# A change to a kernel

A Trainium2 kernel in raw Bass. Each change is traced through the code before it is run; then its result is given, and at the end why.

## The inputs

From the reference program:

~~~python
D_MODEL = 1024
BATCH = 1
SEQ = 512
DEPTH = 1
N_META = 16
BLOCK_Q = 128
EPS = 1e-6
NEG_INF = -1e30
SSM_WIDTH = D_MODEL // 2
SSM_GROUP = 16
SSM_GROUPS = SSM_WIDTH // SSM_GROUP
SSM_STATE = 64
DT_MIN = 1e-3
DT_MAX = 1e-1
ATT_HEADS = 4
QK_DIM = 64
V_DIM = 2 * QK_DIM
ATT_WIDTH = ATT_HEADS * V_DIM
QK_COLS = ATT_HEADS * 2 * QK_DIM
IN_COLS = SSM_WIDTH + 2 * QK_COLS + ATT_WIDTH + 2 * D_MODEL
SPLITS = (SSM_WIDTH,
          SSM_WIDTH + QK_COLS,
          SSM_WIDTH + 2 * QK_COLS,
          SSM_WIDTH + 2 * QK_COLS + ATT_WIDTH,
          SSM_WIDTH + 2 * QK_COLS + ATT_WIDTH + D_MODEL)
D_FF = ((8 * D_MODEL // 3 + 127) // 128) * 128
CONV_W = 3
DEPTH_2 = 2
CHUNK = 64
D_MIX = D_MODEL
GROUP_W = D_MIX // 4
NORM_EPS = 1e-6
MASK_VALUE = -1e30
GATE_FLOOR = 1e-20
A_KERNEL = 31
B_HEADS = 4
B_DK = GROUP_W // B_HEADS
B_DV = GROUP_W // B_HEADS
C_HEADS = 4
C_HEADDIM = GROUP_W // C_HEADS
C_GROUPS = 2
C_STATE = 128
C_CONV = 4
D_HEADS = 4
D_Q_RANK = 256
def setup_inputs(seed=0):
    out = dict(first_inputs(seed))
    for name, value in second_inputs(seed + 1).items():
        if name != "x":
            out[name + "_2"] = value
    return out
def setup_inputs(seed=0):
    import zlib
    import numpy as np
    out = dict(_drawn_inputs(seed))
    spreads = {}
    factors = {'ssm_a_re': 8.0,
     'ssm_a_im': 2.803,
     'ssm_log_dt': 2.808,
     'ssm_b_re': 3.942,
     'ssm_b_im': 3.935,
     'ssm_c_re': 3.981,
     'ssm_c_im': 3.941,
     'ssm_glu_b': 8.0,
     'q_norm_g': 4.218,
     'k_norm_g': 4.335,
     'subln_g': 3.981,
     'conv_b': 6.959,
     'post_norm_g_2': 3.042,
     'a_dw_b_2': 4.817,
     'a_ln_g_2': 8.0,
     'a_ln_b_2': 8.0,
     'a_pw_b_2': 5.95,
     'b_norm_g_2': 6.365,
     'c_norm_g_2': 3.848,
     'd_qa_g_2': 8.0,
     'd_kva_g_2': 8.0}
    for name, (base, spread) in spreads.items():
        noise = np.random.default_rng([zlib.crc32(name.encode()), seed]).standard_normal(out[name].shape)
        drawn = base * np.exp(spread * noise) if base else spread * noise
        out[name] = jnp.asarray(drawn.astype(out[name].dtype))
    for name, factor in factors.items():
        out[name] = (out[name] * factor).astype(out[name].dtype)
    return out
~~~

## The kernel

This version passes the check below. Parts that the changes do not touch are left out, as marked.

~~~python
from contextlib import ExitStack
import numpy as np
import concourse.bass as bass
from concourse import mybir
F32 = mybir.dt.float32
I32 = mybir.dt.int32
ACT = mybir.ActivationFunctionType
ALU = mybir.AluOpType
AX = mybir.AxisListType
P = 128
D = 1024
KD = D // P
NMETA = 16
SEQ = 512
T = SEQ + NMETA
H = T // 2
WSLOTS = 4
# ... lines 18 to 49 left out
BANK = {name: i % 4 for i, name in enumerate(PHASE1)}
# ... lines 51 to 74 left out
class Tally:
    def __init__(self, who, eng, sems):
        self.who, self.eng, self.sems, self.base = who, eng, sems, {}
    def __call__(self, name, add=1):
        self.base[name] = self.base.get(name, 0) + add
        return self.now(name)
    def now(self, name):
        return self.sems[name], self.base.get(name, 0)
def build(nc, a, out):
    with ExitStack() as ctx:
        def sb(name, shape, dt=F32):
            return ctx.enter_context(nc.sbuf_tensor(name, shape, dt))
        SEMS = {}
# ... lines 88 to 90 left out
        PS = [ctx.enter_context(nc.psum_tensor(f"PS{p}", [P, 2, 512], F32)) for p in range(4)]
# ... lines 92 to 96 left out
        for p in range(4):
            sem(f"act_full{p}")
            sem(f"dve_full{p}")
            sem(f"free{p}")
        for k in range(KD):
            sem(f"x_in{k}")
# ... lines 103 to 115 left out
        ring = sb("ring", [P, WSLOTS, 1024])
        X = sb("X", [P, KD, T])
        HN = sb("HN", [P, KD, T])
        R = sb("R", [P, T])
# ... lines 120 to 124 left out
        def c(name, lo=0, n=None, rows=P):
            s, e = CC[name]
            return cst[0:rows, s + lo:e if n is None else s + lo + n]
        def v1(name, k=0, n=1):
            return par1[:, V1[name][0] + k:V1[name][0] + k + n]
# ... lines 130 to 160 left out
        gate_room = PJ[:].rearrange("p a b -> p (a b)")[:, 12 * T:28 * T]
# ... lines 162 to 166 left out
        RT = X
        at[0] = 0
        SX = cut(3 * 2 * T, 3, 2, T)
        WC = cut(2 * T, 2, T)
# ... lines 171 to 177 left out
        epsc = sb("epsc", [P, 4])
        junk = sb("junk", [P, 8])
        at[0] = 0
        JK2 = cut(T)
        at[0] = 0
        TH = cut(4 * T, 4, T)
# ... lines 184 to 215 left out
        HNf = HN[:].rearrange("p a b -> p (a b)")
        XK = X[:, :, NMETA:T]
# ... lines 218 to 255 left out
        KRR = R[:, 0:SEQ]
        AC4 = R[0:4, 0:SEQ]
# ... lines 258 to 263 left out
        HNY = HN[:, :, 0:SEQ]
# ... lines 265 to 267 left out
        KHT = PJ2[:, 8:10, :].rearrange("p a b -> p (a b)")[:, 0:768].rearrange("p (t c) -> p t c", t=3)
        CK = PJ2[:, 17, :]
        CQ = PJ2[:, 18:20, :]
        WD = PJ2[:, 17:19, :].rearrange("p a b -> p (a b)").rearrange("p (a b c) -> p a b c", a=2, b=4)
        BT = PJ2[:, 17:19, :].rearrange("p a b -> p (a b)").rearrange("p (t c) -> p t c", t=4)
        QR = PJ2[:, 20:24, :]
# ... lines 274 to 279 stand in the diff
            return PS[p][:].rearrange("p a b -> p (a b)")
        def halves(p, rows=P):
            return PS[p][0:rows, :, 0:H]
        def two(ap):
            return ap.rearrange("p (a b) -> p a b", a=2)
        block = ctx.enter_context(nc.Block())
        @block.sync
        def _(sp):
            n = Tally("sp", sp, SEMS)
# ... lines 289 to 306 stand in the diff
                load(k)
            sp.wait_ge(SEMS["qk_n"], 1)
            for t in range(KD):
                sp.dma_start(X[:, t, :], a["xT"][t]).then_inc(SEMS["x_again"], 16)
            for k in range(34, a["wst"].shape[0]):
                load(k)
            for h, q in enumerate(HF):
                for t in range(KD):
                    sp.wait_ge(SEMS["x2"], (LAYERS - 1) * 2 * KD + h * KD + t + 1)
                    sp.dma_start(out[t][:, q], XK[:, t, q]).then_inc(SEMS["out_done"], 16)
            sp.wait_ge(SEMS["out_done"], 2 * 16 * KD)
        @block.tensor
        def _(pe):
            n = Tally("pe", pe, SEMS)
            mm = nc.tensor.matmul
            for p in range(4):
                n.base[f"free{p}"] = 1
            def put(p, counted=True):
                pe.wait_ge(*n.now(f"free{p}"))
                if counted:
                    n.base[f"free{p}"] = n.base.get(f"free{p}", 0) + 1
            def slot(k):
# ... lines 329 to 358 stand in the diff
                            freed(ins, (k - 1) % 4)
                ins.then_inc(SEMS[f"act_full{p}"], 1)
            def sumsq(name):
                p = BANK[name]
                pe.wait_ge(*n("qk_sq"))
                put(p)
                for h in range(2):
                    ins = mm(PS[p][:, h, 0:H], c("pair64"), R[:, h * H:h * H + H], start=True, stop=True)
                ins.then_inc(SEMS[f"act_full{p}"], 1)
            def cols132(p, i):
                return PS[p][:, i // 2, (i % 2) * NB4:(i % 2) * NB4 + NB4]
            def s5_out(a):
                p = BANK[f"y{a}"]
                pe.wait_ge(*n("s5_s"))
                put(p)
                for i in range(4):
                    k = 4 * i + a
                    mm(cols132(p, i), TOEP[:, k, :], SU[:, a, i, :], start=True, stop=False)
# ... lines 377 to 384 stand in the diff
                sumsq(f"nq{j - 1}")
            proj(8, BANK["k0"])
            sumsq("nq3")
            pe.wait_ge(*n("bb_raw"))
            pe.wait_ge(*n("bb"))
            for g in range(4):
                p = BANK[f"tr{g}"]
                put(p)
                for x in range(8):
                    ins = nc.tensor.transpose(ps(p)[:, x * P:x * P + P], BB[:, g // 2, 8 * (g % 2) + x, :], c("ident"))
                ins.then_inc(SEMS[f"act_full{p}"], 1)
            pe.wait_ge(SEMS["s5_in"], 16)
            pe.wait_ge(*n("cc"))
            p = BANK["km"]
            put(p)
            for x in range(4):
                for r in range(2):
                    for q in range(4):
                        o = PS[p][32 * q:32 * q + 32, x // 2, (x % 2) * P:(x % 2) * P + P]
                        ins = mm(o, RAW[:, r, 4 * x + q, :], S5C[:, r, 4 * x + q, 0:P], start=(r == 0), stop=(r == 1))
            ins.then_inc(SEMS[f"act_full{p}"], 1)
            proj(9, BANK["k1"])
            sumsq("nk0")
            pe.wait_ge(*n("s5_bt"))
            for a_ in range(4):
                for r in range(2):
                    p = BANK[f"x{a_}{'ri'[r]}"]
                    put(p)
                    for i in range(4):
                        ins = mm(cols132(p, i), SBT[:, r, 4 * i + a_, :], SU[:, a_, i, :], start=True, stop=True)
                    ins.then_inc(SEMS[f"act_full{p}"], 1)
            proj(10, BANK["k2"])
# ... lines 417 to 419 left out
            proj(11, BANK["k3"])
            sumsq("nk2")
            put(0)
            put(1)
            over = {(0, 1): 3, (4, 1): 0, (4, 2): 1, (KD - 1, 2): 2}
            def meta(b0):
                for q in range(4):
                    b = b0 + q
                    ins = mm(PS[0][32 * q:32 * q + 32, 0, :], HN[:, b, 0:32], ring[:, b // 2, (b % 2) * 512:(b % 2) * 512 + 512],
# ... lines 429 to 431 left out
            for b in range(KD):
                if b % 2 == 0:
                    slot(b // 2)
                if b == KD - 1:
                    meta(4)
                for t in range(1, 5):
                    q0 = TILES[t][0]
                    if (b, t) == (0, 4):
                        put(2)
                    ins = mm(PS[t // 2][:, t % 2, :], HN[:, b, q0:q0 + P],
                             ring[:, b // 2, (b % 2) * 512:(b % 2) * 512 + 512], start=(b == 0), stop=(b == KD - 1))
                    if (b, t) in over:
                        freed(ins, over[b, t])
                    elif b == KD - 1 and t in (1, 3, 4):
                        ins.then_inc(SEMS[f"act_full{t // 2}"], 1)
# ... lines 447 to 454 left out
            mm(PS[2][0:NMETA, 1, :], c("fold"), V[:, 0, :], start=True, stop=True).then_inc(SEMS["v_part"], 1)
            proj(16, 0)
            proj(17, 1)
            def gate_half(k, h):
                if h == 0:
                    slot(k % 4)
                pe.wait_ge(*n.now(f"g_free{h}"))
                n(f"g_free{h}")
                for b in range(KD):
                    ins = mm(PS[h][:, 1, 0:H], ring[:, k % 4, b * P:b * P + P], HN[:, b, h * H:h * H + H],
                             start=(b == 0), stop=(b == KD - 1))
                    if h == 0 and b == 0:
                        freed(ins, (k - 1) % 4)
                ins.then_inc(SEMS["g_full"], 1)
            def score(head, t):
# ... lines 470 to 473 left out
                main = [PS[2 + j][0:rows, 0, 0:min(keys, 512)] for j in range(2)]
                far = [PS[2][0:rows, 1, 16 * j:16 * j + 16] for j in range(2)]
                put(2)
# ... lines 477 to 481 left out
                put(3)
# ... lines 483 to 486 left out
            def turn(t):
                q0, rows = TILES[t]
                pe.wait_ge(*n("w_comb"))
                put(0, False)
                for b in range(t + 1):
                    k0 = TILES[b][0]
                    o = PS[0][:, 0, (b - 1) * P:(b - 1) * P + rows] if b else PS[3][:, 1, 0:rows]
                    ins = nc.tensor.transpose(o, WC[0:rows, t % 2, k0:k0 + P], c("ident", 0, rows, rows))
                ins.then_inc(SEMS["act_full0"], 1)
            def weigh(h, t):
                q0, rows = TILES[t]
                pe.wait_ge(*n("wt_ready"))
                put(1)
                for b in range(t + 1):
                    ins = mm(PS[1][0:rows, 0, 0:P], WT[:, b, 0:rows], V[:, b, bass.ds(h * P, P)],
# ... lines 502 to 542 left out
            for m in range(4):
# ... lines 544 to 553 left out
                ins.then_inc(SEMS[f"act_full{m}"], 1)
            pe.wait_ge(*n("o_norm"))
            for h in range(HEADS):
# ... lines 557 to 560 left out
                ins.then_inc(SEMS[f"act_full{h}"], 1)
# ... lines 562 to 598 left out
            def product(i, x):
# ... lines 600 to 622 left out
                for b in range(4):
                    if i == WO and x in (0, 1, 4):
                        pe.wait_ge(SEMS["hn_ready"], hn0 + {0: 1, 1: 5, 4: 9}[x] + b)
# ... lines 626 to 629 left out
            def half_sum(h):
                at = AT["n", h]
                bank_free(at)
                pe.wait_ge(*n("sq_sum"))
                pe.wait_ge(SEMS["sq_ready"], n.base["sq_ready"] - (4 if h == 0 else 0))
                for k in range(6 - h, KD):
                    ins = mm(PS[at % 8 // 2][:, at % 2, 0:257], c("ones"), HN[:, k, half[h]], start=(k == 6 - h), stop=(k == KD - 1))
                ins.then_inc(SEMS["act_full0"], 1)
# ... lines 638 to 703 left out
            for l in range(LAYERS):
# ... lines 705 to 719 left out
                def d_sums():
# ... lines 721 to 726 left out
                    mm(bank(3), c("ones"), SQD[:, 2, :], start=True, stop=True).then_inc(SEMS["ba3"], 1)
# ... lines 728 to 918 left out
                def c_sums():
                    pe.wait_ge(*n("c_tok"))
                    for g in range(2):
                        take(4 + g)
                        mm(bank(4 + g), c("ones"), SQC[:, g, :], start=True, stop=True).then_inc(SEMS[f"ba{4 + g}"], 1)
                def head(j, h, lo=0, hi=KD, first=False):
# ... lines 925 to 928 left out
                    for x in range(lo, hi):
                        if j == 0:
                            pe.wait_ge(*n("hn_ready"))
# ... lines 932 to 936 left out
                def first_sum(h):
                    take(3)
                    pe.wait_ge(*n("sq_sum") if h == 0 else n.now("sq_sum"))
                    for k in range(5, KD):
                        if k > 5:
                            pe.wait_ge(SEMS["sq_ready"], n.base["sq_ready"] + 8 + 2 * h)
# ... lines 943 to 1058 left out
                for i in range(4):
                    j = NPROJ + i
                    slot(j % WSLOTS)
                    take(j % 2)
                    for x, src in enumerate((24, 25, 26, 27, 20, 21, 22, 23)):
# ... lines 1064 to 1066 left out
                        ins = mm(bank(j % 2), ring[:, j % WSLOTS, b * P:b * P + P], PJ2[:, src, :], start=(x == 0), stop=(x == KD - 1))
                        if x == 0:
                            freed(ins, (j - 1) % WSLOTS)
                    ins.then_inc(SEMS[f"ba{j % 2}"], 1)
                def tail(i, h, lo=0, hi=KD):
                    j = NPROJ + i
                    if lo == 0:
                        if h == 0:
                            slot(j % WSLOTS)
                        take(j % 2)
                    for x, src in enumerate((24, 25, 26, 27, 20, 21, 22, 23)):
# ... lines 1078 to 1080 left out
                        ins = mm(bank(j % 2)[:, 0:256], ring[:, j % WSLOTS, b * P:b * P + P], PJ2[:, src, HF[h]],
                                 start=(x == 0), stop=(x == KD - 1))
                        if x == 0 and (i == 4) == (h == 0):
                            freed(ins, (j - 1) % WSLOTS)
                    if hi == KD:
                        ins.then_inc(SEMS[f"ba{j % 2}"], 1)
                def post_sum(h):
                    take(2)
                    pe.wait_ge(*n("y_sum"))
                    mm(bank(2)[:, 0:256], c("ones"), PJ2[:, KD - 2, HF[h]], start=True, stop=False)
                    pe.wait_ge(*n("y_sq", KD if h == 0 else 4))
                    mm(bank(2)[:, 0:256], c("ones"), PJ2[:, KD - 1, HF[h]], start=False, stop=True).then_inc(SEMS["ba2"], 1)
                def pre_sum(h):
                    take(3)
                    for k in range(KD):
                        pe.wait_ge(*n("sq_ready"))
                        ins = mm(bank(3)[:, 0:256], c("ones"), HN[:, k, HF[h]], start=(k == 0), stop=(k == KD - 1))
# ... lines 1098 to 1119 left out
        def _(act):
            n = Tally("act", act, SEMS)
            af = nc.scalar.activation
            def step(ins):
                ins.then_inc(SEMS["act_step"], 1)
                act.wait_ge(*n("act_step"))
# ... lines 1126 to 1130 left out
            def norm(src, ready, nb=2, width=H):
                log_exp()
                for k in range(KD):
                    ready(k)
                    af(HN[:, k, 0:nb * width], src[:, k, :], ACT.Square).then_inc(SEMS["sq_ready"], 1)
                root(nb, width)
            def root(nb=2, width=H):
                act.wait_ge(*n("act_full0"))
                step(af(R[:, 0:nb * width].rearrange("p (a b) -> p a b", a=nb), PS[0][:, 0:nb, 0:width], ACT.Ln,
                        bias=epsc[:, 0:1], scale=1.0 / D))
                af(R[:, 0:nb * width], R[:, 0:nb * width], ACT.Exp, scale=-0.5).then_inc(SEMS["rms_root"], 1)
# ... lines 1142 to 1151 stand in the diff
            af(CO, CO, ACT.Sin)
            af(SI, SI, ACT.Sin).then_inc(SEMS["trig"], 1)
            step(act.drain())
            af(DK.rearrange("p a (i n) -> p a i n", i=4),
               MG[:, :, 4].rearrange("p (i a) -> p a i", a=4).unsqueeze(3).broadcast_to([P, 4, 4, NB4]),
               ACT.Copy).then_inc(SEMS["dk"], 1)
            log_exp()
            def evac1(name, dst):
                p = BANK[name]
                act.wait_ge(*n(f"act_full{p}"))
                af(two(PJ[:, dst, :]), halves(p), ACT.Copy).then_inc(SEMS[f"free{p}"], 1)
            def square(dst):
                step(act.drain())
                af(R[:, :], PJ[:, dst, :], ACT.Square).then_inc(SEMS["qk_sq"], 1)
            def sqroot(name, j):
                p = BANK[name]
                act.wait_ge(*n(f"act_full{p}"))
                af(two(RT[:, j, :]), halves(p), ACT.Ln, bias=epsc[:, 0:1], scale=1.0 / 64).then_inc(SEMS[f"free{p}"], 1)
                step(act.drain())
                af(RT[:, j, :], RT[:, j, :], ACT.Exp, scale=-0.5).then_inc(SEMS["qk_root"], 1)
# ... lines 1172 to 1182 left out
            step(act.drain())
# ... lines 1184 to 1195 left out
            for g in range(4):
                p = BANK[f"tr{g}"]
                act.wait_ge(*n(f"act_full{p}"))
# ... lines 1199 to 1202 left out
            p = BANK["km"]
            act.wait_ge(*n(f"act_full{p}"))
            for s_ in range(4):
                for q in range(4):
                    ins = af(TOEP[32 * s_:32 * s_ + 32, q::4, 96 - 32 * s_:P].rearrange("p (a b) n -> p a b n", a=2),
                             PS[p][32 * q:32 * q + 32, :, 0:256].rearrange("p a (b n) -> p a b n", b=2)[:, :, :, 0:32 * s_ + 32], ACT.Copy)
# ... lines 1209 to 1213 left out
            for a_ in range(4):
                for r in range(2):
                    p = BANK[f"x{a_}{'ri'[r]}"]
                    act.wait_ge(*n(f"act_full{p}"))
                    af(two(XS[:, a_, r, :]), halves(p), ACT.Copy).then_inc(SEMS[f"free{p}"], 1)
                mark("s5_x")
            def s5_y_done(a):
                act.wait_ge(*n(f"act_full{BANK[f'y{a}']}"))
                act.sem_inc(SEMS["s5_s_free"], 1)
            def s5_y(a):
                p = BANK[f"y{a}"]
                for t in range(4):
                    ins = af(PJ[32 * a:32 * a + 32, 0:4, t::4].rearrange("p (i j) n -> p i j n", i=2),
                             PS[p][32 * t:32 * t + 32, :, 0:2 * NB4].rearrange("p i (j n) -> p i j n", j=2), ACT.Copy)
# ... lines 1228 to 1243 left out
            af(V[:, 0, :], PS[0][:, 0, :], ACT.Copy).then_inc(SEMS["v_fold"], 1)
            for t in range(1, 5):
                if t in (1, 2, 4):
                    act.wait_ge(*n(f"act_full{t // 2}"))
                ins = af(V[:, t, :], PS[t // 2][:, t % 2, :], ACT.Copy)
# ... lines 1249 to 1251 left out
            af(V[0:NMETA, 0, :], PS[2][0:NMETA, 1, :], ACT.Copy).then_inc(SEMS["free2"], 1)
            mark("v_ready")
            s5_y(3)
            for k in range(2):
                act.wait_ge(*n(f"act_full{k}"))
                af(two(PJ[:, 12 + k, :]), halves(k), ACT.Tanh, scale=0.5).then_inc(SEMS[f"free{k}"], 1)
            act.wait_ge(*n("qk_n"))
            step(act.drain())
            af(PJ[:, 0:4, :], PJ[:, 0:4, :], ACT.Gelu_apprx_tanh).then_inc(SEMS["ys_gelu"], 1)
            def gate(k, h):
                act.wait_ge(*n("g_full"))
                af(PJ[:, 12 + k, h * H:h * H + H], PS[h][:, 1, 0:H], ACT.Tanh, scale=0.5).then_inc(SEMS[f"g_free{h}"], 1)
# ... lines 1264 to 1271 left out
            def turned(t):
                q0, rows = TILES[t]
                act.wait_ge(*n("act_full0"))
                if t:
                    af(WT[:, 1:t + 1, 0:rows], PS[0][:, 0, 0:t * P].rearrange("p (a b) -> p a b", b=P)[:, :, 0:rows], ACT.Copy)
                af(WT[0:NMETA, 0, 0:rows], PS[3][0:NMETA, 1, 0:rows], ACT.Copy).then_inc(SEMS["wt_ready"], 1)
            def weighed(h, t):
# ... lines 1279 to 1282 left out
                af(OR[0:rows, h * 5 + t, :], PS[1][0:rows, 0, 0:P], ACT.Copy, scale=rs).then_inc(SEMS["free1"], 1)
# ... lines 1284 to 1317 left out
            step(act.drain())
            step(af(st[:, OS:OS + 5 * HEADS], st[:, OS:OS + 5 * HEADS], ACT.Ln, bias=epsc[:, 0:1], scale=1.0 / P))
            af(st[:, OS:OS + 5 * HEADS], st[:, OS:OS + 5 * HEADS], ACT.Exp, scale=-0.5).then_inc(SEMS["o_root"], 1)
            gate(15, 1)
            for m in range(4):
                act.wait_ge(*n(f"act_full{m}"))
                af(two(TH[:, m, :]), halves(m), ACT.Tanh, scale=0.5, bias=glub2[:, m:m + 1]).then_inc(SEMS["glu_th"], 1)
            for h in range(HEADS):
                act.wait_ge(*n(f"act_full{h}"))
                af(PJ[:, h + 4, 0:NMETA], ps(h)[:, 0:NMETA], ACT.Copy, scale=lamc[:, 6:7])
                af(PJ[:, h + 4, NMETA:T], ps(h)[:, P:P + SEQ], ACT.Copy, scale=lamc[:, 6:7]).then_inc(SEMS[f"free{h}"], 1)
# ... lines 1329 to 1331 left out
            def square(k, q):
                act.wait_ge(*n("h_ready"))
                af(HN[:, k, q], X[:, k, q], ACT.Square).then_inc(SEMS["sq_ready"], 1)
            def half_rms(h):
                b, q = AT["n", h] % 8, half[h]
                act.wait_ge(*n("act_full0"))
                af(R[:, q], PS[b // 2][:, b % 2, 0:257], ACT.Ln, bias=epsc[:, 0:1], scale=1.0 / D).then_inc(SEMS["n_read"], 1)
                step(act.drain())
                af(R[:, q], R[:, q], ACT.Exp, scale=-0.5).then_inc(SEMS["rms_root"], 1)
# ... lines 1341 to 1393 left out
            for l in range(LAYERS):
# ... lines 1395 to 1444 left out
                def first_square(k, q):
                    act.wait_ge(*n("x1_ready"))
                    af(HN[:, k, q], XK[:, k, q], ACT.Square).then_inc(SEMS["sq_ready"], 1)
                def first_root(q):
                    full(3)
                    released(af(R[:, q], bank(3)[:, 0:256], ACT.Ln, bias=epsc[:, 0:1], scale=1.0 / D), 3)
                    step(act.drain())
                    af(R[:, q], R[:, q], ACT.Exp, scale=-0.5).then_inc(SEMS["rms_root"], 1)
# ... lines 1453 to 1479 left out
                step(act.drain())
                af(RD[:, :, :], RD[:, :, :], ACT.Exp, scale=-0.5).then_inc(SEMS["d_root"], 1)
# ... lines 1482 to 1487 left out
                af(R[0:4, 0:SEQ], R[0:4, 0:SEQ], ACT.Ln, bias=epsc[0:4, 2:3]).then_inc(SEMS["c_act"], 1)
# ... lines 1489 to 1492 left out
                af(LB[:, 4:6], LB[:, 4:6], ACT.Tanh, scale=0.5).then_inc(SEMS["b_act"], 1)
# ... lines 1494 to 1512 left out
                for h in range(HEADS):
# ... lines 1514 to 1524 left out
                    if h == 2:
                        act.wait_ge(*n("a_dve"))
                        af(SQA[:, :, :], CA[:, :, :], ACT.Square).then_inc(SEMS["a_sq"], 1)
# ... lines 1528 to 1540 left out
                    if h == 2:
# ... lines 1542 to 1544 left out
                        step(act.drain())
                        af(RA, RA, ACT.Exp, scale=-0.5).then_inc(SEMS["a_act"], 1)
# ... lines 1547 to 1567 left out
                    if h == 2:
                        c_tanh(1)
                        act.wait_ge(*n("a_dve"))
                        af(SQA[:, :, :], CA[:, :, :], ACT.Tanh, scale=0.5).then_inc(SEMS["a_act"], 1)
# ... lines 1572 to 1594 left out
                af(WCOL[:, :, :], WCOL[:, :, :], ACT.Exp).then_inc(SEMS["c_act"], 1)
# ... lines 1596 to 1598 left out
                af(DD[:, :, :], DD[:, :, :], ACT.Exp).then_inc(SEMS["c_act"], 1)
                act.wait_ge(*n("b_dve"))
                af(SQB[:, :, :], ACC[:, :, :], ACT.Square).then_inc(SEMS["b_tok"], 1)
# ... lines 1602 to 1607 left out
                step(act.drain())
                af(RB[:, :, :], RB[:, :, :], ACT.Exp, scale=-0.5).then_inc(SEMS["b_act"], 1)
# ... lines 1610 to 1615 left out
                af(SQC[:, :, :], YC[:, :, :], ACT.Square).then_inc(SEMS["c_tok"], 1)
# ... lines 1617 to 1619 left out
                step(act.drain())
                af(RC[:, :, :], RC[:, :, :], ACT.Exp, scale=-0.5).then_inc(SEMS["c_act"], 1)
# ... lines 1622 to 1624 left out
                def evac_y(i, q, w=256):
                    full(i % 2)
                    af(PJ2[:, i, q], bank(i % 2)[:, 0:w], ACT.Square).then_inc(SEMS["y_sq"], 1)
                    released(af(HNY[:, i, q], bank(i % 2)[:, 0:w], ACT.Copy), i % 2)
                def half_root(b, q):
                    full(b)
                    released(af(R[:, q], bank(b)[:, 0:256], ACT.Ln, bias=epsc[:, 0:1], scale=1.0 / D), b)
                    step(act.drain())
                    af(R[:, q], R[:, q], ACT.Exp, scale=-0.5).then_inc(SEMS["rms_root"], 1)
                def squares(k0, q):
                    for k in range(k0, k0 + 4):
                        act.wait_ge(*n("x2"))
                        af(HN[:, k, q], XK[:, k, q], ACT.Square).then_inc(SEMS["sq_ready"], 1)
                more = l + 1 < LAYERS
                for i in range(4):
                    evac_y(i, slice(0, SEQ), SEQ)
# ... lines 1641 to 1663 left out
        def _(pool):
            n = Tally("pool", pool, SEMS)
            tt = nc.gpsimd.tensor_tensor
            def step(ins):
                ins.then_inc(SEMS["pool_step"], 1)
                pool.wait_ge(*n("pool_step"))
# ... lines 1670 to 1679 left out
            for a_ in range(4):
# ... lines 1681 to 1686 left out
                step(outer(PT[:, 1, :], 1, 0, a_))
                tt(q[:, 0, :], q[:, 0, :], PT[:, 0, :], ALU.subtract)
                step(tt(q[:, 1, :], q[:, 1, :], PT[:, 1, :], ALU.add))
                pool.sem_inc(SEMS["s5_ph"], 1)
                if a_ == 1:
                    pool.wait_ge(*n("toep_k"))
                    for s_ in range(4):
                        rows = slice(32 * s_, 32 * s_ + 32)
                        o = TOEP[rows, :, 96 - 32 * s_:P - 32 * s_]
                        ins = tt(o, o, RAW[rows, 4, :, :], ALU.add)
                    step(ins)
# ... lines 1698 to 1701 left out
            for l in range(LAYERS):
# ... lines 1703 to 1710 left out
                step(tt(KRR[rr, :], KRR[rr, :], SIN[rr, :], ALU.mult))
                tt(KF[rr, :, :], wide(PJ2[rr, 16, :], HEADS), wide(KRR[rr, :], HEADS), ALU.add)
                for h in range(HEADS):
                    pool.wait_ge(*n("d_qe"))
                    tt(QF[rr, h, :], QF[rr, h, :], COS[rr, :], ALU.mult)
                    step(tt(QR[rr, h, :], QR[rr, h, :], SIN[rr, :], ALU.mult))
# ... lines 1717 to 1729 left out
        def _(dve):
# ... lines 1731 to 1733 left out
            def link(ins):
                ins.then_inc(SEMS["dve_step"], 1)
                dve.wait_ge(*n("dve_step"))
            def mark(name):
                dve.drain().then_inc(SEMS[name], 1)
            def post(name):
                dve.sem_inc(SEMS[name], 1)
            def join():
                link(dve.drain())
            v.memset(epsc[:, 0:1], EPS)
            v.memset(epsc[:, 1:2], 1e-5)
            v.memset(epsc[:, 2:3], 1.0)
# ... lines 1746 to 1755 stand in the diff
            LR, LI = LRI[:, 0], LRI[:, 1]
            lam0 = V1["lam"][0]
            lamv = par1[:, lam0:lam0 + 256].rearrange("p (a b c) -> p a b c", a=2, b=2)
            link(tt(T2[:, 0, 0:128].rearrange("p (a c) -> p a c", a=2), lamv[:, :, 0, :], lamv[:, :, 1, :], ALU.mult))
            v.tensor_reduce(lamc[:, 0:2], T2[:, 0, 0:128].rearrange("p (a c) -> p a c", a=2), AX.X, ALU.add)
            ts(lamc[:, 5:6], v1("qg"), 0.125, None, ALU.mult)
            ts(lamc[:, 6:7], v1("subg"), 1.0 - LAM_INIT, None, ALU.mult)
# ... lines 1763 to 1772 left out
            def mults(lo, m):
                return c("mult", lo, m).unsqueeze(1).broadcast_to([P, 16, m])
            tt(ard, are, dt, ALU.mult)
            link(tt(th, aim, dt, ALU.mult))
            tt(MG[:, :, :], col16(ard, 5), mults(0, 5), ALU.mult)
# ... lines 1778 to 1798 stand in the diff
            link(tt(ca, ca, ka, ALU.add))
            ts(ca, ca, PIF, -PIF, ALU.min, ALU.max)
            link(ts(sa, sa, PIF, -PIF, ALU.min, ALU.max))
            post("trig_arg")
            dve.wait_ge(*n("trig"))
            link(tt(lamc[:, 4:5], lamc[:, 2:3], lamc[:, 3:4], ALU.subtract))
# ... lines 1805 to 1838 left out
            post("bb")
# ... lines 1840 to 1844 left out
            post("cc")
            def qk_norm(j):
                dve.wait_ge(*n("qk_root"))
                gain = lamc[:, 5:6] if j < 4 else v1("kg")
                link(stt(PJ[:, 4 + j, :], PJ[:, 4 + j, :], gain, RT[:, j, :], ALU.mult, ALU.mult))
            for j in range(4):
                qk_norm(j)
            for a_ in range(4):
                pr, pi = PH[:, a_ % 2, 0, :], PH[:, a_ % 2, 1, :]
                xr, xi = XS[:, a_, 0, :], XS[:, a_, 1, :]
                t0, t1 = T2[:, 0, :], T2[:, 1, :]
# ... lines 1856 to 1859 left out
                tt(t0, pr, xr, ALU.mult)
# ... lines 1861 to 1863 left out
                tt(t0, t0, t1, ALU.add)
                link(tt(xi, xi, xr, ALU.subtract))
                v.tensor_tensor_scan(t1, DK[:, a_, :], t0, 0.0, ALU.mult, ALU.add)
# ... lines 1867 to 1871 left out
                tt(t0, pi, xr, ALU.mult)
                link(tt(xi, pi, t1, ALU.mult))
                tt(s0, s0, four(t0), ALU.subtract)
                link(tt(s1, s1, four(xi), ALU.add))
                post("s5_s")
                post("s5_ph_free")
                qk_norm(4 + a_)
            post("qk_n")
# ... lines 1880 to 1886 left out
            def scores(h, t):
# ... lines 1888 to 1891 left out
                for j in range(2):
                    dve.wait_ge(*n(f"dve_full{2 + j}"))
                    if j == 0 and keys > 512:
                        far = c("dist", SEQ - P + NMETA - q0 + 512, 16, rows).unsqueeze(1).broadcast_to([rows, 2, 16])
                        stt(SX[0:rows, t % 3, :, 512:keys], far, slope,
                            PS[2][0:rows, 1, 0:32].rearrange("p (j k) -> p j k", j=2), ALU.mult, ALU.add)
                    stt(SX[0:rows, t % 3, j, 0:main], c("dist", SEQ - P + NMETA - q0, main, rows), slope,
                        PS[2 + j][0:rows, 0, 0:main], ALU.mult, ALU.add).then_inc(SEMS[f"free{2 + j}"], 1)
                join()
                col = MX + 2 * (t % 3)
                v.tensor_reduce(st[0:rows, col:col + 2], SX[0:rows, t % 3, :, 0:keys], AX.X, ALU.max,
# ... lines 1903 to 1939 left out
            def sums(i):
# ... lines 1941 to 1944 left out
                a11, a12 = ring[:, sa, 0:512], ring[:, sa, 512:1024]
                a21, a22 = ring[:, sv, 0:512], ring[:, sv, 512:1024]
# ... lines 1947 to 1951 left out
                post("sa_ready")
            half = [slice(14 + 257 * h, 271 + 257 * h) for h in range(2)]
            def quarters(rows):
                return [rows[:, 0:4, q] for q in half], [rows[:, 4:8, q] for q in half]
            def side_sums(lo, hi):
                link(tt(TB[:, 1], hi[1], TB[:, 0], ALU.subtract))
                post("tb_ready")
                link(tt(TB[:, 2], hi[1], lo[1], ALU.subtract))
                post("tb_ready")
                link(tt(TB[:, 3], hi[0], TB[:, 1], ALU.subtract))
                post("tb_ready")
            mlo, mhi = quarters(PJ[:, 12:20, :])
            for m in range(KD):
# ... lines 1965 to 1972 left out
                if m == 3:
                    post("mix_ready")
                    link(tt(TB[:, 0], mlo[1], mlo[0], ALU.subtract))
                    post("tb_ready")
                if m == 6:
                    sums(0)
            post("mix_ready")
            side_sums(mlo, mhi)
            def part(i, x, w=257):
                at = AT[i, x]
                dve.wait_ge(SEMS["ff_p"], DONE[i, x])
                return PS[at % 8 // 2][:, at % 2, 0:w]
# ... lines 1985 to 1989 left out
            def out_first(i):
                x0, (u2, _) = X[:, 2 * i, half[0]], kept_sums(i)
# ... lines 1992 to 1998 left out
            def out_over(i):
                x0, (u2, _) = X[:, 2 * i, half[1]], kept_sums(i)
# ... lines 2001 to 2004 left out
            def out_lower(i):
                x1, (u2, u3) = X[:, 2 * i + 1, half[0]], kept_sums(i)
# ... lines 2007 to 2010 left out
                if i > 1:
                    mark("h_ready")
            def out_last(i):
                x1, (_, u3) = X[:, 2 * i + 1, half[1]], kept_sums(i)
                link(tt(UU[:, 1], u3, kept(i, 3), ALU.add))
# ... lines 2016 to 2022 stand in the diff
                    stt(HN[:, k, half[h]], X[:, k, half[h]], v1("g2", k), R[:, half[h]], ALU.mult, ALU.mult)\
                        .then_inc(SEMS["hn_ready"], 1)
            both = slice(14, T)
            dve.wait_ge(SEMS["x_again"], 16 * KD)
            out_first(0)
# ... lines 2028 to 2046 left out
            post("sq_sum")
# ... lines 2048 to 2050 left out
            dve.wait_ge(*n("rms_root"))
# ... lines 2052 to 2054 left out
            post("sq_sum")
# ... lines 2056 to 2059 left out
            dve.wait_ge(*n("rms_root"))
# ... lines 2061 to 2066 left out
            def hid_sum(x, i, m):
# ... lines 2068 to 2075 left out
                if x == 3:
                    link(tt(hid_t(3, i, m), h1, hid_t(1, i, m), ALU.subtract))
                    post("dt_ready")
            lo, hi = quarters(HN[:, :, :])
            link(tt(TB[:, 0], lo[1], lo[0], ALU.subtract))
            post("tb_ready")
            side_sums(lo, hi)
            sums(5)
            for j in range(NFF):
                i = WO + j
                def col(name):
                    return v1(name, j)
# ... lines 2088 to 2102 left out
                post("ffc")
# ... lines 2104 to 2131 left out
            post("d_trig_arg")
            dve.wait_ge(*n("d_trig"))
            link(ts(SIN[:, :], SIN[:, :], c("sgn"), None, ALU.mult))
            def total(m):
                i = UP1 + m
                u2, u3 = UU[:, 0, 0:256], UU[:, 1, 0:256]
                x0, x1 = X[:, 2 * m, NMETA:T], X[:, 2 * m + 1, NMETA:T]
# ... lines 2139 to 2145 left out
                link(tt(x0[:, 256:512], x0[:, 256:512], u3, ALU.add))
                tt(x0[:, 256:512], x0[:, 256:512], part(i, 4, 256), ALU.add).then_inc(SEMS["ff_u"], 1)
                mark("x1_ready")
                tt(u3, u2, part(i, 5, 256), ALU.add).then_inc(SEMS["ff_u"], 1)
                link(tt(x1[:, 256:512], x1[:, 256:512], s5, ALU.add))
                tt(x1[:, 0:256], x1[:, 0:256], u3, ALU.add)
# ... lines 2152 to 2158 stand in the diff
                    sums(UP1 + g)
                for k in range(2 * m, 2 * m + 2):
                    dve.wait_ge(*n("sq_ready"))
                    if k:
                        link(tt(HN[:, k, 0:SEQ], HN[:, k, 0:SEQ], HN[:, k - 1, 0:SEQ], ALU.add))
            post("sq_sum")
            def first_norm(q):
                dve.wait_ge(*n("rms_root"))
                for k in range(KD):
                    stt(HN[:, k, q], XK[:, k, q], v2(0, "pre", k), R[:, q], ALU.mult, ALU.mult).then_inc(SEMS["hn_ready"], 1)
# ... lines 2169 to 2185 left out
            post("x1_ready")
# ... lines 2187 to 2196 left out
            for l in range(LAYERS):
# ... lines 2198 to 2204 left out
                stt(R[0:4, 0:SEQ], DT4, -1.0, DT4, ALU.mult, ALU.max).then_inc(SEMS["c_dve"], 1)
# ... lines 2206 to 2210 left out
                link(stt(DT4, DT4, 0.0, R[0:4, 0:SEQ], ALU.max, ALU.add))
# ... lines 2212 to 2234 left out
                def b_prep():
# ... lines 2236 to 2249 left out
                    post("b_mul")
# ... lines 2251 to 2510 left out
                def residual(q):
                    dve.wait_ge(*n("rms_root"))
# ... lines 2513 to 2515 left out
                def half_norm(q):
                    dve.wait_ge(*n("rms_root"))
                    for k in range(KD):
                        stt(HN[:, k, q], XK[:, k, q], v2(l + 1, "pre", k), R[:, q], ALU.mult, ALU.mult).then_inc(SEMS["hn_ready"], 1)
# ... lines 2520 to 2546 left out
def layout(x):
# ... lines 2548 to 2598 left out
    z["par1"] = table(VEC1, {
        "g1": cols(f["norm1_g"][0]), "qg": np.tile(f["q_norm_g"][0], 2)[:, None], "kg": np.tile(f["k_norm_g"][0], 2)[:, None],
# ... lines 2601 to 2661 left out
~~~

## The check

Each version is built for the chip and then run in the instruction-level simulator with its race detector on. The run must end, and the outputs must be finite and agree with the reference within bounds. A version can fail by a data race, a semaphore race, a deadlock, NaN or inf, wrong values, a read of memory that it has not written, or a refusal by the build. The simulator fills memory that was never written with NaN and refuses most reads of bytes that still belong to an earlier tile. The race detector takes semaphore waits and drains, with what follows from them, as order. Queue order serves between TensorE's matmuls and transposes, except in the row-tile case below; on another engine it does not order a compute instruction's write after an earlier compute instruction's read, whatever the distance. It also counts as data races, when nothing orders them, two engines on one PSUM bank and 32-partition quadrant, reads included; two matmuls from different row tiles of one tiling mode into one bank and quadrant; and two Pool instructions in which different Q7 cores both read or both write the same 16 partitions, the cores being counted from each operand's start partition. A wait on an engine's compute instruction covers its earlier compute instructions. Most reads of SBUF or PSUM bytes last written under another tensor's name are refused, padding included.

## Change 1, to the kernel above

~~~diff
--- before.py
+++ after.py
@@ -274,6 +274,7 @@
         KF = PJ2[:, 24:28, :]
         rr = slice(64, QKR)
         HF = [slice(0, 256), slice(256, 512)]
+        HX = [slice(0, H), slice(H, T)]
         def bank(b):
             return PS[b // 2][:, b % 2, :]
         def ps(p):
@@ -289,18 +290,21 @@
             head = 3 * P + 28
             sp.dma_start(cst[:, 0:head], a["cst"][:, 0:head]).then_inc(SEMS["ones_in"], 16)
             sp.dma_start(par1[:, :], a["par1"]).then_inc(SEMS["par_in"], 16)
-            for t in range(KD):
-                sp.dma_start(X[:, t, :], a["xT"][t]).then_inc(SEMS[f"x_in{t}"], 16)
             w = a["wst"]
             def load(k):
                 if k >= WSLOTS:
                     sp.wait_ge(*n(f"w_free{k % WSLOTS}"))
                 sp.dma_start(ring[:, k % WSLOTS, :], w[k]).then_inc(SEMS[f"w_ready{k % WSLOTS}"], 16)
             n.base["w_free3"] = 1
+            def x_half(q):
+                for t in range(KD):
+                    sp.dma_start(X[:, t, q], a["xT"][t][:, q]).then_inc(SEMS[f"x_in{t}"], 16)
+            x_half(HX[0])
             for k in range(3):
                 load(k)
+            x_half(HX[1])
+            load(3)
             sp.dma_start(V[:, :, :], a["s5w"]).then_inc(SEMS["s5_in"], 16)
-            load(3)
             sp.dma_start(cst[:, head:], a["cst"][:, head:]).then_inc(SEMS["cst_in"], 16)
             sp.dma_start(POS[:, :], a["pos"]).then_inc(SEMS["pos_in"], 16)
             for k in range(WSLOTS, 34):
@@ -329,30 +333,40 @@
                 pe.wait_ge(*n(f"w_ready{k}", 16))
             def freed(ins, k):
                 ins.then_inc(SEMS[f"w_free{k}"], 1)
-            def norm_sum():
-                put(0, False)
+            def norm_sum(h):
+                if h == 0:
+                    put(0, False)
                 for k in (0, 1, 2, 3, KD - 1):
                     if k < 4:
                         pe.wait_ge(*n("sq_ready"))
                     else:
                         pe.wait_ge(*n("sq_sum"))
                         n("sq_ready", 4)
-                    for h in range(2):
-                        ins = mm(PS[0][:, h, 0:H], c("ones"), HN[:, k, h * H:(h + 1) * H], start=(k == 0), stop=(k == KD - 1))
+                    ins = mm(PS[0][:, h, 0:H], c("ones"), HN[:, k, HX[h]], start=(k == 0), stop=(k == KD - 1))
                 ins.then_inc(SEMS["act_full0"], 1)
                 n("hn_ready", KD)
             def chunk_in(b):
                 s, value = n.now("hn_ready")
                 pe.wait_ge(s, value - (KD - 1 - b))
             pe.wait_ge(SEMS["ones_in"], 16)
-            norm_sum()
-            def proj(k, p, first=False):
+            def proj_half(j, h):
+                p = BANK[f"u{j}"]
+                if h == 0:
+                    slot(j)
+                    put(p)
+                for b in range(KD):
+                    if j == 0:
+                        chunk_in(b)
+                    ins = mm(PS[p][:, h, 0:H], ring[:, j, b * P:b * P + P], HN[:, b, HX[h]], start=(b == 0), stop=(b == KD - 1))
+                    if h == 1 and b == 0:
+                        freed(ins, (j - 1) % 4)
+                if h == 1:
+                    ins.then_inc(SEMS[f"act_full{p}"], 1)
+            def proj(k, p):
                 slot(k % 4)
                 put(p)
                 for h in range(2):
                     for b in range(KD):
-                        if first and h == 0:
-                            chunk_in(b)
                         ins = mm(PS[p][:, h, 0:H], ring[:, k % 4, b * P:b * P + P], HN[:, b, h * H:h * H + H],
                                  start=(b == 0), stop=(b == KD - 1))
                         if h == 0 and b == 0:
@@ -377,8 +391,14 @@
                     mm(cols132(p, i), S5C[:, 0, k, 32:160], SS[:, 0, i, 0:NB4], start=False, stop=False)
                     ins = mm(cols132(p, i), S5C[:, 1, k, 32:160], SS[:, 1, i, 0:NB4], start=False, stop=True)
                 ins.then_inc(SEMS[f"act_full{p}"], 1)
+            norm_sum(0)
+            proj_half(0, 0)
+            proj_half(1, 0)
+            norm_sum(1)
+            proj_half(2, 0)
+            proj_half(3, 0)
             for j in range(4):
-                proj(j, BANK[f"u{j}"], j == 0)
+                proj_half(j, 1)
             proj(4, BANK["q0"])
             for j in (1, 2, 3):
                 proj(4 + j, BANK[f"q{j}"])
@@ -1142,10 +1162,13 @@
             log_exp()
             act.wait_ge(SEMS["par_in"], 16)
             af(s5c[:, 0, :], par1[:, V1["ldt"][0]:V1["ldt"][1]], ACT.Exp).then_inc(SEMS["s5_dt"], 1)
-            for k in range(KD):
-                act.wait_ge(SEMS[f"x_in{k}"], 16)
-                af(HN[:, k, :], X[:, k, :], ACT.Square).then_inc(SEMS["sq_ready"], 1)
-            root()
+            for h, q in enumerate(HX):
+                for k in range(KD):
+                    act.wait_ge(SEMS[f"x_in{k}"], 16 * (h + 1))
+                    af(HN[:, k, q], X[:, k, q], ACT.Square).then_inc(SEMS["sq_ready"], 1)
+                act.wait_ge(*n("act_full0"))
+                step(af(R[:, q], PS[0][:, h, 0:H], ACT.Ln, bias=epsc[:, 0:1], scale=1.0 / D))
+                af(R[:, q], R[:, q], ACT.Exp, scale=-0.5).then_inc(SEMS["rms_root"], 1)
             act.wait_ge(*n("trig_arg"))
             af(MG[:, :, :], MG[:, :, :], ACT.Exp)
             af(lamc[:, 2:4], lamc[:, 0:2], ACT.Exp)
@@ -1746,10 +1769,6 @@
             v.memset(junk[:, :], 0.0).then_inc(SEMS["eps_ready"], 1)
             for p in range(4):
                 dve.sem_inc(SEMS[f"free{p}"], 1)
-            def norm(x, gain, width, t0=0):
-                dve.wait_ge(*n("rms_root"))
-                for k in range(KD):
-                    stt(HN[:, k, 0:width], x[:, k, :], gain(k), R[:, 0:width], ALU.mult, ALU.mult).then_inc(SEMS["hn_ready"], 1)
             dve.wait_ge(SEMS["par_in"], 16)
             dt, ard, th, t5, th4, th16, th48, fr, nfi, w = (s5c[:, k, :] for k in range(10))
             are, aim = (par1[:, V1[k][0]:V1[k][1]] for k in ("are", "aim"))
@@ -1778,21 +1797,29 @@
             reduced(th, t5)
             link(ts(th4, th, 4.0, None, ALU.mult))
             reduced(th4, t5)
+            def squares_half(h):
+                for k in range(5, KD):
+                    dve.wait_ge(SEMS["sq_ready"], KD * h + k + 1)
+                    link(tt(HN[:, k, HX[h]], HN[:, k, HX[h]], HN[:, k - 1, HX[h]], ALU.add))
+                post("sq_sum")
+            def norm_half(h):
+                for k in range(KD):
+                    dve.wait_ge(SEMS[f"x_in{k}"], 16 * (h + 1))
+                dve.wait_ge(*n("rms_root"))
+                for k in range(KD):
+                    stt(HN[:, k, HX[h]], X[:, k, HX[h]], v1("g1", k), R[:, HX[h]], ALU.mult, ALU.mult).then_inc(SEMS["hn_ready"], 1)
+            squares_half(0)
             link(ts(th16, th4, 4.0, None, ALU.mult))
             reduced(th16, t5)
+            norm_half(0)
             link(ts(th48, th16, 3.0, None, ALU.mult))
             reduced(th48, t5)
-            for k in range(5, KD):
-                dve.wait_ge(SEMS["sq_ready"], k + 1)
-                link(tt(HN[:, k, :], HN[:, k, :], HN[:, k - 1, :], ALU.add))
-            post("sq_sum")
             tt(SI[:, :, 0:5], col16(th, 5), mults(0, 5), ALU.mult)
             tt(SI[:, :, 5:17], col16(th4, S5B), mults(5, S5B), ALU.mult)
             link(tt(SI[:, :, 17:28], col16(th48, S5A), mults(17, S5A), ALU.mult))
             sa, ca, ka = SIN[:, 0:448], COS[:, 0:448], T2[:, 0, 0:448]
-            for k in range(KD):
-                dve.wait_ge(SEMS[f"x_in{k}"], 16)
-            norm(X[:, :, :], lambda k: v1("g1", k), T)
+            squares_half(1)
+            norm_half(1)
             reduced(sa, ka)
             link(ts(ca, sa, float(np.pi / 2), None, ALU.add))
             link(ts(ka, ca, float(np.pi), -2 * float(np.pi), ALU.is_gt, ALU.mult))
@@ -2016,7 +2043,7 @@
                 tt(x1, x1, UU[:, 1], ALU.add)
                 mark("h_ready")
             def squares_added(k, q, value):
-                dve.wait_ge(SEMS["sq_ready"], KD + value)
+                dve.wait_ge(SEMS["sq_ready"], 2 * KD + value)
                 link(tt(HN[:, k, q], HN[:, k, q], HN[:, k - 1, q], ALU.add))
             def half_norm2(h, k0):
                 for k in range(k0, k0 + 4):
@@ -2152,7 +2179,7 @@
                 link(tt(x1[:, 256:512], x1[:, 256:512], u3, ALU.add))
                 tt(x1[:, 0:256], x1[:, 0:256], part(i, 6, 256), ALU.add).then_inc(SEMS["ff_u"], 1)
                 mark("x1_ready")
-            n.base["sq_ready"] = KD + 12
+            n.base["sq_ready"] = 2 * KD + 12
             for m in range(3):
                 total(m)
                 for g in range(3 * m + 3, min(3 * m + 6, KH)):
~~~

### Trace

1. The hunks, in order.
- Slices: adds `HX = [slice(0, H), slice(H, T)]`, with H = 264 and T = 528.
- `sp`: X arrives in two sets of eight DMAs. Each pair for a tile t increments the same `x_in{t}`. `load(3)` moves ahead of `s5w`.
- `pe`: `norm_sum(h)` and `proj_half(j, h)` touch PS[0] and the u banks, and `act_full0`, `w_free*`, `hn_ready`, `sq_ready`, `sq_sum`.
- `pe` order: norm 0, u0 and u1 first halves, norm 1, u2 and u3 first halves, then four second halves.
- `act`: squares and root run per half, waiting `x_in{k}` for 16 and then 32.
- `dve`: `norm` is removed; `squares_half` and `norm_half` are added.
- Two constants grow from KD to 2*KD.

2. Ring slots. Does the split free a slot too early? `proj_half(j, 1)` at b == 0 runs `freed(ins, (j - 1) % 4)`. For j = 0 it raises `w_free3` to 1, and SP starts with `n.base["w_free3"] = 1`, so `load(7)` needs 2. That second increment comes from `proj(4)`, after `proj_half(3, 1)`. For j = 1, slot 0 is freed after `proj_half(0, 1)`, the last reader of slot 0; matmuls complete in program order. `slot(j)` runs only at h == 0, adding 16 once per slot. Loads 0 to 3 have no wait in SP, so SP is not held up. The ring counts hold.

3. PSUM and `act_full0`. `norm_sum(0)` writes PS[0][:, 0], and ACT reads it with `PS[0][:, h, 0:H]` after count 1. If u0 sits in PS[0], `proj_half(0, 0)` writes the same bank. Its `chunk_in(0)` needs `hn_ready` at 8 - 7 = 1, which follows `rms_root`, which follows the Ln under `step`. `norm_sum(1)` then writes PS[0][:, 1], another 2 KiB bank, with no `put`; nothing has yet read that bank. ACT reads it after count 2. `proj_half(0, 1)` needs `hn_ready` at 16 - 7 = 9 for b = 0 and 16 for b = 7, which follows the second root. `start` and `stop` groups stay one per bank, each closed before the next opens there. Which bank `BANK` gives each u name is on a line left out; the `hn_ready` order covers PS[0] in any case.

4. `hn_ready` for the other first halves. `proj_half(1, 0)`, `(2, 0)` and `(3, 0)` do not wait on it. `proj_half(0, 0)`, earlier in PE program order, waited for 8 at b = 7. Second halves of u1 to u3 stand behind the wait for 16. This closes on the PE queue's own earlier waits.

5. `sq_ready`, `sq_sum` and the constants. ACT now raises `sq_ready` 16 times. PE adds four ones and a 4 per call, so 16. `squares_half(0)` waits 6, 7, 8; `squares_half(1)` waits 14, 15, 16. HN[7] becomes the sum of 4 to 7, and PE reads tiles 0, 1, 2, 3 and 7. The later absolute users became `2 * KD + value` and `2 * KD + 12`, which match an offset of 8 more. `half_sum` uses `n.base`. `hn0` is set on a line left out.

6. Is there a cycle? DVE posts `sq_sum` in `squares_half(0)` before it waits for `rms_root` in `norm_half(0)`. PE's `norm_sum(0)` needs `ones_in`, `free0`, `sq_ready` 1 to 4 and `sq_sum` 1. ACT then roots, squares the second half, and waits for `act_full0` at 2; PE reaches that after u0 and u1 first halves, which need `hn_ready` 8 from `norm_half(0)`. DVE next posts `sq_sum` 2. No wait points backwards.

7. HN and R overwrites. `norm_half(0)` overwrites the first-half squares only after `rms_root` 1, hence after `act_full0` 1 and PE's reads. ACT's later square into `R[:, :]` follows evacuation of projections that waited for `hn_ready` 16, so DVE's reads of R are done. Both ACT operands, `R[:, q]` and `PS[0][:, h, 0:H]`, are [128, 264] fp32, a legal PSUM-to-SBUF form.

8. The X loads. Before, each `x_in{t}` had one DMA and the wait was for its whole 16. Now `x_half(HX[0])` issues `X[:, t, q]` with `.then_inc(SEMS[f"x_in{t}"], 16)`, three ring loads follow without a wait, and `x_half(HX[1])` issues the second DMA on the same semaphore. For t = 0, seven X DMAs and three loads separate them; for t = 7, the three loads and seven others. No `sp.wait_ge` stands between, since `load(k)` waits only for k >= 4. Can the wait for 16 be met by the second DMA's increments?

9. ACT waits `act.wait_ge(SEMS[f"x_in{k}"], 16 * (h + 1))`: at h = 0, 16. Each DMA spans 128 partitions, so it spreads over 16 engines, each posting its own +1. The Trainium skill's "DMA: Bandwidth & Descriptors" states that completion on an issuing engine is not FIFO. It also states that two DMAs in flight on one semaphore let a wait for the first pass on the second's early completions; one semaphore per in-flight slot is called for. For k = 0, the count 16 can be, for example, 15 from half 0 and 1 from half 1, with eight partitions of half 0 not landed. The issue distance on SP gives no order.

10. Does another line order the pair? `norm_half(0)` uses the same count of 16 on DVE, with the same ambiguity. `ones_in` and `par_in` are other DMAs' semaphores. ACT's square of half 0 waits on nothing else that covers X. The wait for 32 at h = 1 is sound, being the full total of both DMAs. `x_again` and `out_done` also share a semaphore among DMAs, but their waits are for the whole total.

11. So each `x_in{k}` wait for 16 is one that increments of two unordered DMAs can meet. The consequent read of X before half 0 lands would be a data race of the same origin, but the ambiguous wait is the fault itself and stands on every build. The other counts balance. The forecast is a semaphore race at the first `x_in` wait for 16. What could spare it is a detector that counts DMAs of one queue as finishing in order.

Verdict before the run: it fails with a semaphore race (chance of passing: 13 in 100).

### Result

The version failed with a semaphore race.

~~~text
SemaphoreRace: SP (I-65) increments semaphore 133:x_in0 from 16 to 32 and is not ordered after Activation (I-5285)'s wait for it >= 16, which can be met by SP (I-54) (incremented it to 16) and also by this update: on hardware the wait may pass after either.
~~~

## Trying a fix

Steps 8 to 11 found this fault. SP (I-54) is the first-half DMA of tile 0 and SP (I-65) the second-half one; both raise `x_in0`, and Activation (I-5285) is the wait for 16. The same pairing stands for all eight tiles and in `norm_half(0)`.

~~~diff
--- before.py
+++ after.py
@@ -101,4 +101,5 @@
         for k in range(KD):
             sem(f"x_in{k}")
+        sem("x_far")
         for k in range(WSLOTS):
             sem(f"w_ready{k}")
@@ -276,4 +277,6 @@
         HF = [slice(0, 256), slice(256, 512)]
         HX = [slice(0, H), slice(H, T)]
+        def x_wait(k, h):
+            return (SEMS["x_far"], 16 * KD) if h else (SEMS[f"x_in{k}"], 16)
         def bank(b):
             return PS[b // 2][:, b % 2, :]
@@ -297,11 +300,11 @@
                 sp.dma_start(ring[:, k % WSLOTS, :], w[k]).then_inc(SEMS[f"w_ready{k % WSLOTS}"], 16)
             n.base["w_free3"] = 1
-            def x_half(q):
+            def x_half(h):
                 for t in range(KD):
-                    sp.dma_start(X[:, t, q], a["xT"][t][:, q]).then_inc(SEMS[f"x_in{t}"], 16)
-            x_half(HX[0])
+                    sp.dma_start(X[:, t, HX[h]], a["xT"][t][:, HX[h]]).then_inc(SEMS["x_far" if h else f"x_in{t}"], 16)
+            x_half(0)
             for k in range(3):
                 load(k)
-            x_half(HX[1])
+            x_half(1)
             load(3)
             sp.dma_start(V[:, :, :], a["s5w"]).then_inc(SEMS["s5_in"], 16)
@@ -1165,5 +1168,5 @@
             for h, q in enumerate(HX):
                 for k in range(KD):
-                    act.wait_ge(SEMS[f"x_in{k}"], 16 * (h + 1))
+                    act.wait_ge(*x_wait(k, h))
                     af(HN[:, k, q], X[:, k, q], ACT.Square).then_inc(SEMS["sq_ready"], 1)
                 act.wait_ge(*n("act_full0"))
@@ -1805,5 +1808,5 @@
             def norm_half(h):
                 for k in range(KD):
-                    dve.wait_ge(SEMS[f"x_in{k}"], 16 * (h + 1))
+                    dve.wait_ge(*x_wait(k, h))
                 dve.wait_ge(*n("rms_root"))
                 for k in range(KD):
~~~

Each `x_in{k}` now has one DMA and a wait for its whole 16. The second halves share `x_far`, whose only wait is for the full total of 128, so no partial count can pass. The cost is one more semaphore and a second-half start that needs all eight tiles. No wait is added to SP, so no cycle appears. A left-out count that the split did not update could still show as a second fault. Chance of passing: 83 in 100.

The patched version passed the check.

The pass confirms the cause, though the patched version was not run on a chip. It cures the fault: each wait on X now covers a full total. "whose only wait is for the full total of 128" is wrong in number: `x_far` has two such wait lines, ACT's and that in `norm_half(1)`. The patch gives up the tile-by-tile start of ACT's second-half squares. The left-out count that the forecast feared did not show.

## Why change 1 failed

A wait for part of a semaphore's total is sound if the increments beyond it are ordered after the wait or after those it counts; here they are neither. The message applies this, and the DMA page of the Trainium skill agrees: completion is not FIFO per issuing engine. A chip could therefore square stale X. Before the change each `x_in{t}` had one DMA before these waits, so 16 was the whole total.

The trace in hindsight. The forecast of the failure was right, and by the real cause. Steps 8 and 9 decided it, and they hold. Step 11's doubt, that the detector might count one queue's DMAs as finishing in order, is settled by the message. The bank of u0 in step 3, `hn0` in step 5 and the evacuation before `square` in step 7 rested partly on left-out lines. The patched version passed the whole check, so no second fault that the check can find lay behind the first.

To carry over. When one DMA is split into two that increment the same semaphore, check whether any wait for less than their total is left while both can be in flight; issue order on the queue does not tell which one met it.
